# A change to a kernel

A Trainium2 kernel in Tile. Each change is traced through the code before it is run; then its result is given, and at the end why.

## The inputs

From the reference program:

~~~python
D_MODEL = 1024
BATCH = 1
SEQ = 1024
DEPTH = 2
N_A = DEPTH // 2
N_B = DEPTH - N_A
CHUNK = 128
D_GATE = D_MODEL
N_GROUPS = 8
GROUP_DIM = D_GATE // N_GROUPS
N_HEADS = 8
HEAD_DIM = 64
V_DIM = 2 * HEAD_DIM
QK_WIDTH = N_HEADS * 2 * HEAD_DIM
V_WIDTH = N_HEADS * V_DIM
Q_BLOCK = 128
D_FF = int(math.ceil(8 * D_MODEL / 3 / 256) * 256)
EPS = 1e-6
kernel_name = "yoco_gmlp_diffattn_alibi_swiglu"
_drawn_inputs = setup_inputs
def setup_inputs(seed: int = 0) -> dict:
    key = jax.random.key(seed)
    ks = jax.random.split(key, 20)
    f32 = jnp.float32
    def w(k, shape, fan_in):
        return jax.random.normal(k, shape, f32) * (fan_in ** -0.5)
    def gain(k, shape):
        return 1.0 + 0.05 * jax.random.normal(k, shape, f32)
    return {
        "x": jax.random.normal(ks[0], (BATCH, SEQ, D_MODEL), f32),
        "a_norm": gain(ks[1], (N_A, D_MODEL)),
        "a_w_in": w(ks[2], (N_A, D_MODEL, 2 * D_GATE), D_MODEL),
        "a_v_norm": gain(ks[3], (N_A, D_GATE)),
        "a_w_sp": w(ks[4], (N_A, N_GROUPS, CHUNK, CHUNK), CHUNK),
        "a_b_sp": 1.0 + 0.1 * jax.random.normal(ks[5], (N_A, N_GROUPS, CHUNK), f32),
        "a_w_out": w(ks[6], (N_A, D_GATE, D_MODEL), D_GATE),
        "ffn_norm": gain(ks[7], (DEPTH, D_MODEL)),
        "ffn_w_gu": w(ks[8], (DEPTH, D_MODEL, 2 * D_FF), D_MODEL),
        "ffn_w_down": w(ks[9], (DEPTH, D_FF, D_MODEL), D_FF),
        "kv_norm": gain(ks[10], (D_MODEL,)),
        "kv_w": w(ks[11], (D_MODEL, QK_WIDTH + V_WIDTH), D_MODEL),
        "b_norm": gain(ks[12], (N_B, D_MODEL)),
        "b_w_q": w(ks[13], (N_B, D_MODEL, QK_WIDTH), D_MODEL),
        "b_lambda": 0.1 * jax.random.normal(ks[14], (N_B, 4, HEAD_DIM), f32),
        "b_subln": gain(ks[15], (N_B, V_DIM)),
        "b_w_o": w(ks[16], (N_B, V_WIDTH, D_MODEL), V_WIDTH),
        "final_norm": gain(ks[17], (D_MODEL,)),
    }
def setup_inputs(seed=0):
    import zlib
    import numpy as np
    out = dict(_drawn_inputs(seed))
    spreads = {}
    factors = {'b_norm': 2.912}
    for name, (base, spread) in spreads.items():
        noise = np.random.default_rng([zlib.crc32(name.encode()), seed]).standard_normal(out[name].shape)
        drawn = base * np.exp(spread * noise) if base else spread * noise
        out[name] = __import__('jax').numpy.asarray(drawn.astype(out[name].dtype))
    for name, factor in factors.items():
        out[name] = (out[name] * factor).astype(out[name].dtype)
    return out
~~~

## The kernel

This version passes the check below. Parts that the changes do not touch are left out, as marked.

~~~python
import math
from contextlib import ExitStack, contextmanager
import concourse.bass as bass
import concourse.tile as tile
from concourse import mybir
from concourse.masks import make_identity
from concourse._compat import with_exitstack
F32 = mybir.dt.float32
F32R = mybir.dt.float32r
BF16 = mybir.dt.bfloat16
AF = mybir.ActivationFunctionType
ALU = mybir.AluOpType
PSUM = bass.MemoryType.PSUM
P = 128
D = 1024
S = 1024
KD = D // P
NT = S // P
# ... lines 19 to 26 left out
class Tensor:
    def __init__(self, tc, engine):
        self.tc, self.engine, self.kept = tc, engine, None
# ... lines 30 to 33 left out
    def _keep(self, i):
        if self.kept is not None:
# ... lines 36 to 38 left out
    def note(store, name, i):
        store.setdefault(name, []).append(i.ins)
    @contextmanager
    def keep(self, store, name):
        before = self.kept
# ... lines 44 to 48 left out
        line = [i for n in names for i in store[n]]
# ... lines 50 to 53 left out
def trunk(ctx, tc, out, x, a_norm, w_z, w_u, gv, w_spT, b_sp, w_out, ffn_norm, w_gu, w_down,
          kv_norm, w_k, w_v, b_norm, w_q, b_lambda, b_subln, w_o, final_norm):
    nc = tc.nc
    V, A, G = nc.vector, nc.scalar, nc.gpsimd
    T = Tensor(tc, nc.tensor)
    def pool(stack, name, bufs=1, **kw):
        return stack.enter_context(tc.tile_pool(name=name, bufs=bufs, reuse_waits="tile", **kw))
    def right(stack, name, bufs=1):
        return pool(stack, name, bufs, side="right")
# ... lines 63 to 74 left out
    A.activation(dump, mhalf, AF.Gelu_apprx_tanh)
    def col(ap, n, name):
# ... lines 77 to 83 left out
    def new_x(src=None):
        ts = [xs.tile([P, D], F32, name="x", tag="xs") for _ in range(NT)]
        ts = ts[4:] + ts[:4]
        for t in range(NT):
            if src is not None:
                nc.sync.dma_start(out=ts[t], in_=src[t])
# ... lines 90 to 96 left out
    HALF = (slice(0, 512), slice(512, 1024))
    marks = {}
    class Norm:
        def __init__(self, c, acc, sq):
            self.c, self.n, self.acc, self.sq, self.parts = c, c.stop - c.start, acc, sq, []
        def add(self, x, last=False):
            part = self.acc if not self.parts else self.sq()
            A.activation(part, x[:, self.c], AF.Square)
# ... lines 105 to 108 left out
        def finish(self, col, row, name=None):
            nt = self.n // P
            with T.keep(line, name and name + ("col",)):
                for j in range(nt):
                    for i, p in enumerate(self.parts):
                        T.matmul(col[:, j:j + 1], p[:, j * P:j * P + P], mean, start=i == 0, stop=i == len(self.parts) - 1)
            m = sm.tile([P, 4], F32, name="nm4")
            i = V.tensor_scalar(m[:, :nt], col[:, :nt], EPS, None, ALU.add)
            if name:
                T.note(line, name + ("mean",), i)
            r = sm.tile([P, 4], F32, name="nr4")
            marks["pow"] = G.tensor_tensor(r[:, :nt], m[:, :nt], mhalf.broadcast_to([P, nt]), op=ALU.pow).ins
            with T.keep(line, name and name + ("row",)):
                for j in range(nt):
                    T.transpose(row[:, j * P:j * P + P], r[:, j:j + 1].broadcast_to([P, P]), ident)
            return r
    def scale(x, c, row, gain=None):
        n = c.stop - c.start
        if gain is None:
            return V.tensor_tensor(x[:, c], x[:, c], row[:, :n], op=ALU.mult)
        return V.scalar_tensor_tensor(x[:, c], x[:, c], gain, row[:, :n], ALU.mult, ALU.mult)
    def split(hi, lo, src):
        A.copy(hi, src)
        return V.tensor_tensor(lo, src, hi.bitcast(F32), op=ALU.subtract)
# ... lines 133 to 139 left out
    class Pieces:
        def __init__(self, raw_pool, raw_tag, w_pools, pattern):
            self.raw, self.raw_tag, self.w, self.pattern, self.n = raw_pool, raw_tag, w_pools, pattern, 0
        def __call__(self, ap, gain=None, raw=None, parts=1):
            if raw is None:
                raw = self.raw.tile([P, 1024], F32, name="raw", tag=self.raw_tag)
            for c in (slice(0, 512), slice(512, 1024)) if parts == 2 and gain is None else (slice(0, 1024),):
# ... lines 147 to 151 left out
            if gain is None:
                for i in range(parts):
                    c = slice(i * 1024 // parts, (i + 1) * 1024 // parts)
                    split(hi[:, c], lo[:, c], raw[:, c])
            elif gain.shape[1] == 2:
                for k in range(2):
                    c = slice(k * 512, k * 512 + 512)
                    A.activation(hi[:, c], raw[:, c], AF.Copy, scale=gain[:, k:k + 1])
                    i = V.scalar_tensor_tensor(lo[:, c], raw[:, c], gain[:, k:k + 1], hi[:, c].bitcast(F32), ALU.mult, ALU.subtract)
                    T.note(line, ("vlo", self.n), i)
            else:
                v = raw.rearrange("p (k c) -> p k c", c=P)
                G.tensor_tensor(v, v, gain.unsqueeze(2).broadcast_to([P, KD, P]), op=ALU.mult)
                for i in range(parts):
                    c = slice(i * 1024 // parts, (i + 1) * 1024 // parts)
                    split(hi[:, c], lo[:, c], raw[:, c])
# ... lines 168 to 175 left out
    line = {}
    def proj_rows(mmp, hT, get_piece, ncb, post, name, skip=0):
        hi, lo = hT
        for cb in range(ncb):
            ws = [get_piece(cb, kp) for kp in range(4)]
            for t in range(0 if cb else skip, NT):
                h, c = t // 4, slice((t % 4) * P, (t % 4) * P + P)
                ps = mmp.tile([P, 512], F32, name="mm")
# ... lines 184 to 193 left out
    xscr = [tc.dram_tile([NT, P, D], F32, name=f"xscr{i}") for i in range(4)]
# ... lines 195 to 197 left out
    def ffn_up(entry, layer, ascr):
        with ExitStack() as st:
            xt = entry.xt
            order = (("T1", "T2", "raw0", "raw1", "T4", "s", "fine", "s1", "S", "w1"), ("T3", "B22", "B21", "B11"))
            if layer:
                order = (("w1", "raw1", "raw0", "S", "s1", "fine", "B11", "T1", "T2", "B21"), ("T4", "s", "T3", "B22"))
            ps = {n: (pool, right)[side](st, f"g{n}{layer}", {"w1": 4}.get(n, 1)) for side in range(2) for n in order[side]}
            w1, op, sp, raw1, raw0 = (ps[n] for n in ("w1", "s", "S", "raw1", "raw0"))
            mmp = [pool(st, f"gmm{n}{layer}", 2, space=PSUM) for n in "ZYX"]
            hi, lo = {}, {}
            for n in ("B11", "B21", "T1", "T2", "B22", "T3", "T4"):
                p = ps[n]
                hi[n] = p.tile([P, 4, 512], F32R, name=n + "h")
                lo[n] = p.tile([P, 4, 512], F32R, name=n + "l")
            def put(n, k, src):
                T.note(line, ("lo", layer, n, k), split(hi[n][:, k], lo[n][:, k], src))
            h0, h1 = HALF
            def difference(name, to, a, b):
                T.note(line, ("d", layer) + name, (V if name == ("T2", 3) else G).tensor_tensor(to, a, b, op=ALU.subtract))
                return to
            sources = {
                "B11": lambda k: entry.scale(k, 0), "B21": lambda k: entry.scale(k + 4, 0), "B22": lambda k: xt[k + 4][:, h1],
                "T1": lambda k: difference(("T1", k), xt[k][:, h0], entry.scale(k, 1), xt[k][:, h0]),
                "T2": lambda k: difference(("T2", k), xt[k][:, h0], entry.scale(k + 4, 1), xt[k][:, h0]),
                "T3": lambda k: difference(("T3", k), xt[k][:, h1], xt[k + 4][:, h1], xt[k][:, h1]),
                "T4": lambda k: difference(("T4", k), xt[k][:, h0], xt[k + 4][:, h0], xt[k][:, h0])}
# ... lines 224 to 232 left out
            else:
                T.order(line, [("outlo", 2, 0), ("sum", 0, 0, 0), ("sum", 0, 0, 1), ("outlo", 2, 1), ("sum", 0, 0, 2), ("sum", 0, 0, 3), ("outlo", 2, 2)])
                wl = lambda i: ("outlo", 6, i)
                sc = lambda k: ("scale", 0, 0, k)
                sm_ = lambda m: ("sum", 0, 1, m)
                b = lambda n, k: ("lo", 0, n, k)
# ... lines 239 to 248 stand in the diff
                    with T.keep(line, name + (k,)):
                        T.matmul(ps, w[:, 0, k], hi[b][:, k], start=start and k == 0, stop=False, skip_group_check=not start)
                        T.matmul(ps, w[:, 0, k], lo[b][:, k], start=False, stop=False, skip_group_check=not start)
                        T.matmul(ps, w[:, 1, k], hi[b][:, k], start=False, stop=k == 3, skip_group_check=not start)
            def snap(name, src):
                r = op.tile([P, 512], F32, name=name)
                A.copy(r, src)
                return r
            def sums(j, gu):
                raw = (raw1 if n_raw[0] % 2 else raw0).tile([P, 2, 2, 4, P], F32, name="graw")
                n_raw[0] += 1
# ... lines 260 to 262 left out
                T.note(line, ("S1", layer, j, gu), G.tensor_tensor(s1, a21, a22, op=ALU.add))
                T.note(line, ("S2", layer, j, gu), G.tensor_tensor(s2, s1, a11, op=ALU.subtract))
                T.note(line, ("S3", layer, j, gu), G.tensor_tensor(a21, a11, a21, op=ALU.subtract))
                return a11, a12, a22, s1, s2, a21, s4
            def sum4(j, gu, a12, s2, s4):
                T.note(line, ("S4", layer, j, gu), G.tensor_tensor(s4, a12, s2, op=ALU.subtract))
            def silu(c):
                A.activation(c, c, AF.Silu)
            def store(ch, h, g, u, to=None):
                to = g if to is None else to
                (V if to is g and ch in (0, NF // 2) else G).tensor_tensor(to, g, u, op=ALU.mult)
                nc.sync.dma_start(out=ascr[ch, :, h * 512:h * 512 + 512], in_=to)
            def unit(gu, res):
                def product(ps, src, b, start):
                    multiply(ps, weight(src, ("w", layer, 0, gu, b)), b, start, (layer, 0, gu, b))
                a11, a12, a22, s1, s2, s3, s4 = sums(0, gu)
                Z, Y, X = (p.tile([P, 512], F32, name="mm") for p in mmp)
# ... lines 280 to 283 left out
                T.note(line, ("c11", layer, 0, gu), V.tensor_tensor(c11, c11, Y, op=ALU.add))
# ... lines 285 to 301 left out
            def finer(n):
                src = [xt[k + (0 if n == "T4" else 4)][:, h1 if n == "B22" else h0] for k in range(4)]
# ... lines 304 to 306 left out
                def room(i):
                    f[i] = halves(op.tile([P, 512], F32, name=next(names)) if n == "T4" else xt[i][:, h1])
                def total(i, x, y):
                    for k in range(2):
                        T.note(line, ("f", layer, n), G.tensor_tensor(f[i][:, k], x(k), y(k), op=ALU.subtract))
                def parts(i):
# ... lines 313 to 319 left out
                    split(*o[i], f[i])
                q0, q1 = slice(0, 256), slice(256, 512)
                for i in range(3):
                    room(i)
                total(0, lambda k: src[k][:, q1], lambda k: src[k][:, q0])
                total(2, lambda k: src[k + 2][:, q1], lambda k: src[k][:, q1])
                total(1, lambda k: src[k + 2][:, q1], lambda k: f[0][:, k])
                if n == "T4":
                    parts(0)
                room(3)
                total(3, lambda k: src[k + 2][:, q0], lambda k: f[1][:, k])
# ... lines 331 to 334 left out
            class Finer:
                def __init__(self, j, n, ag, au, room, end=None):
                    self.j, self.n, self.ag, self.au = j, n, ag, au
                    x, z = room[:, 0:256], room[:, 256:512]
                    self.ps = {1: x, 6: x, 7: x, 4: x, 5: z, 3: z, 2: z if end is None else end}
                    self.starts = (2, 1) if end is None else (1,)
                    a11, a12, a21, a22 = (t[:, i:i + 2] for t in (ag, au) for i in (0, 2))
                    self.s1 = ps["s1"].tile([P, 2, P], F32, name="s1")
                    G.tensor_tensor(self.s1, a21, a22, op=ALU.add)
                    w = weight(ag, ("w", layer, j, n, 1))
                    self.w = {1: w[:, :, 0:2], 2: w[:, :, 2:4]}
                    G.tensor_tensor(a21, a11, a21, op=ALU.subtract)
                    G.tensor_tensor(a11, self.s1, a11, op=ALU.subtract)
                    G.tensor_tensor(a12, a12, a11, op=ALU.subtract)
# ... lines 349 to 364 left out
            class Pair:
                def __init__(self, j):
                    self.j, self.s, self.c, self.ps, self.f = j, [sums(j, gu) for gu in range(2)], {}, {}, {}
                    for gu, (_, a12, _, _, s2, _, s4) in enumerate(self.s):
                        sum4(j, gu, a12, s2, s4)
# ... lines 370 to 382 left out
                def add(self, name, c, src, first=False):
                    if first and name not in self.c:
                        self.c[name] = op.tile([P, 512], F32, name="c" + name)
                    t = self.c[name][:, c]
                    if first:
                        A.copy(t, src)
                    else:
                        V.tensor_tensor(t, t, src, op=ALU.add)
                def plain(self, gu, i):
                    a11, _, _, s1, s2, s3, _ = self.s[gu]
                    src, b = {1: (a11, "B11"), 5: (s1, "T1"), 6: (s2, "T2"), 7: (s3, "T3")}[i]
                    at = (gu, "Z" if i == 5 else "X")
                    if i in (1, 5):
                        self.ps[at] = mmp[0 if i == 5 else 2].tile([P, 512], F32, name="mm")
                    to = self.ps[at]
                    multiply(to, weight(src, ("w", layer, self.j, gu, b)), b, i in (1, 5), (layer, self.j, gu, b))
# ... lines 399 to 411 left out
                    else:
                        self.store("21")
                def store(self, n):
                    j, h = {"11": (0, 0), "12": (0, 1), "21": (1, 0), "22": (1, 1)}[n]
                    store(self.j + j * (NF // 2), h, self.c[n + "0"], self.c[n + "1"], self.c[n + "1"] if n == "12" else None)
                def fine(self, n, i):
                    if i == 2:
                        (_, a12g, a22g, *_, s4g), (_, a12u, a22u, *_, s4u) = self.s
                        name, ag, au = {"a": ("B21", a12g, a12u), "b": ("T4", a22g, a22u), "c": ("B22", s4g, s4u)}[n]
                        room = entry.row(0) if n == "c" else mmp[1].tile([P, 512], F32, name="mm")
                        self.f[n] = Finer(self.j, name, ag, au, room, self.ps[0, "Z"][:, 0:256] if n == "c" else None)
                    to = self.f[n](i)
                    r = {"a": "11", "b": "21", "c": "12"}[n]
                    c0, c1 = slice(0, 256), slice(256, 512)
                    if i == 2:
                        if n == "c":
                            self.add("120", slice(0, 512), self.ps[0, "Z"])
                        else:
                            self.add(r + "0", c0, to, n == "b")
# ... lines 431 to 445 left out
            first = [unit(0, g), unit(1, u)]
            names = entry.names
            for b in ("B11", "B21", "T1", "T2"):
                for gu in range(2):
                    with tc.high_priority(offset=2 * AHEAD):
                        next(first[gu])
                    names += [(layer, 0, gu, b, k) for k in range(4)]
            for n, at in zip(("col", "row"), ((1, "B11", 0), (1, "B11", 2)) if layer else ((1, "B11", 1), (1, "B11", 3))):
                names.insert(names.index((layer, 0, *at)) + 1, (f"x{layer}", 1, n))
            T.order(line, names)
            for n in ("T3", "B22", "T4"):
                for k in range(4):
                    put(n, k, sources[n](k))
                for gu in range(2):
                    next(first[gu], None)
# ... lines 461 to 478 left out
            for c in (c11, c22, c12):
                A.activation(c, c, AF.Silu)
            c21 = op.tile([P, 512], F32, name="c210")
            A.activation(c21, X, AF.Silu)
# ... lines 483 to 486 left out
            first = "g1 u1 g5 g6 b2 g7 b1 a2 u6 a1 u5 b5 c2 c1 a5 b6 c5 b3 e0 u7 a6 a3 c6 b7 c3 a7 b4 e1 c7 a4"
# ... lines 488 to 490 left out
            for j in range(1, NF // 2):
                now = Pair(j)
                ready = j > 1
                for name in (first if j == 1 else final if j == NF // 2 - 1 else usual).split():
# ... lines 495 to 504 left out
    def ffn_down(layer, ascr, xscr, ending):
        half = NF // 2
        groups = ((0, 5), (5, 6))
        with ExitStack() as st:
            def padding(floats):
                pool(st, f"dpad{floats}{layer}").tile([P, floats], F32, name="pad")
            if layer:
                t2_p = right(st, f"dt2{layer}")
                padding(1536)
                np_ = pool(st, f"dn{layer}", 2)
                cp = pool(st, f"comb{layer}", 3)
                padding(256)
                t0_p = pool(st, f"dt0{layer}")
                t1_p = pool(st, f"dt1{layer}")
            else:
                np_ = right(st, f"dn{layer}", 2)
                cp = right(st, f"comb{layer}", 3)
                t0_p = pool(st, f"dt0{layer}")
                t1_p = pool(st, f"dt1{layer}")
                t2_p = pool(st, f"dt2{layer}")
                padding(4864)
            t3_p = pool(st, f"dt3{layer}")
            psp = [[pool(st, f"dps{i}{m}{layer}", 1, space=PSUM) for m in range(4)] for i in range(2)]
            last_load = [None]
            def load(g, j0, n):
                ts = [p.tile([P, 6, k, 512], F32, name=f"t{i}") for i, (p, k) in enumerate(((t0_p, 2), (t1_p, 2), (t2_p, 2), (t3_p, 4)))]
                for q, part, h in ((0, 0, 0), (1, 0, 1), (3, 1, 1), (2, 1, 0)):
                    step = 3 if g or q else 1
                    for i in range(0, n, step):
# ... lines 534 to 536 left out
                        for slot, src in enumerate((ascr[c], w_down[layer, c])):
                            last_load[0] = nc.sync.dma_start(out=ts[q][:, i:e, slot], in_=src[:, :, hs].rearrange("n p c -> p n c"))
                return ts
            def operands(pairs, name, keep=False):
                ops = []
                more = t1_p.tile([P, 3, 2, 2, 512], F32R, name="more", tag="t1") if keep else None
                for i, r in enumerate(pairs):
                    o = more[:, i] if keep and i < 3 else cp.tile([P, 2, 2, 512], F32R, name="comb")
                    A.copy(o[:, 0], r)
                    i = V.tensor_tensor(o[:, 1], r, o[:, 0].bitcast(F32), op=ALU.subtract)
                    T.note(line, name + ("lo",), i)
                    ops.append(o)
                return ops
            def multiply(ps, ops, a_first, start, c=slice(0, 512), whole=None, name=None):
                n = len(ops)
                whole = n if whole is None else whole
# ... lines 553 to 566 left out
            def add(ps, half, cb, c=slice(0, 512), after=None, name=None):
                for m in range(4):
                    d = xt[cb * 4 + m][:, half * 512 + c.start:half * 512 + c.stop]
                    i = V.tensor_tensor(d, d, ps[m][:, c], op=ALU.add)
                    if name:
                        T.note(line, ("add", layer, g, name, m), i)
# ... lines 573 to 575 left out
            xt = None
            for g, (j0, n) in enumerate(groups):
                t0, t1, t2, t3 = load(g, j0, n)
                if xt is None:
                    with tc.issue_after(last_load[0].ins):
                        xt = new_x(xscr)
# ... lines 582 to 588 left out
                for i in range(n):
                    T.note(line, pool_turn, G.tensor_tensor(t3[:, i, 2], t1[:, i, 0], t3[:, i, 0], op=ALU.add))
                    T.note(line, pool_turn, G.tensor_tensor(t3[:, i, 3], t1[:, i, 1], t0[:, i, 1], op=ALU.subtract))
                for i in range(n):
                    T.note(line, pool_turn, G.tensor_tensor(t1[:, i, 0], t0[:, i, 0], t1[:, i, 0], op=ALU.subtract))
                product(Z, [t3[:, i, 2:4] for i in range(n)], True, True, 1)
                add(Z, 1, 1)
                for i in range(n):
                    after_lo(1, i, V.tensor_tensor(t0[:, i, 0], t3[:, i, 2], t0[:, i, 0], op=ALU.subtract))
                    after_lo(1, i, V.tensor_tensor(t0[:, i, 1], t3[:, i, 1], t3[:, i, 3], op=ALU.subtract))
                product(X, [t0[:, i] for i in range(n)], True, False, 2)
                add(X, 0, 1)
                for i in range(n):
                    T.note(line, pool_turn, G.tensor_tensor(t3[:, i, 2], t2[:, i, 0], t0[:, i, 0], op=ALU.subtract))
                for i in range(n):
                    T.note(line, pool_turn, G.tensor_tensor(t1[:, i, 1], t3[:, i, 1], t1[:, i, 1], op=ALU.subtract))
                T.order(line, [pool_turn])
                product(Z, [t3[:, i, 1:3] for i in range(n)], False, False, 3)
                for i in range(n):
                    G.tensor_tensor(t3[:, i, 1], t2[:, i, 1], t0[:, i, 1], op=ALU.subtract)
# ... lines 609 to 618 left out
                end = ending(xt, np_, psp[1 - g % 2], t2_p)
                note = lambda half, q=None: lambda k: end.add(half, k, q)
                add(Z, 0, 1, after=note(0), name=3)
# ... lines 622 to 624 left out
                add(Y, 0, 0, after=note(0))
                end.finish(0)
                product(X, [t1[:, i] for i in range(n)], True, False, 5)
                add(X, 1, 1, after=note(1), name=5)
# ... lines 629 to 635 left out
                for q, c in enumerate(end.cols):
                    multiply(X, ops, True, False, c, 0 if q else n - 3, ("down", layer, q))
                    add(X, 1, 0, c, note(1, q), ("last", q))
# ... lines 639 to 642 left out
                if layer:
# ... lines 644 to 653 left out
                    first = line["dscale", 1]
                    T.order({0: line["acc", 1, 1, 2] + first[:2] + line["down", 1, 2, "mean"] + first[2:] + line["dscale", 2]}, [0])
            return xt
    class Ending:
        def __init__(self, xt, pool, psum, place, layer, cols, spill=None, gain=None):
            self.xt, self.psum, self.place, self.layer, self.cols, self.spill, self.gain = xt, psum, place, layer, cols, spill, gain
            self.pool = pool
            if len(cols) > 1:
                y = place.tile([P, len(cols), NT, 256], F32, name="y", tag="t2")
                self.y = [y[:, i] for i in range(len(cols))]
            acc = pool.tile([P, 2, 512], F32, name="acc", tag="acc", bufs=1)
            sq = self.sq = lambda: pool.tile([P, 512], F32, name="sq", tag="sq")
            self.norms, self.rows = [Norm(HALF[0], acc[:, 0], sq)], {}
            for c in cols:
                self.norms.append(Norm(slice(512 + c.start, 512 + c.stop), acc[:, 1, c], lambda n=c.stop - c.start: sq()[:, :n]))
        def add(self, half, k, q=None):
            norms = self.norms[1:] if half else self.norms[:1]
            for j in range(len(norms)) if q is None else [q]:
                n = norms[j]
                if self.spill is not None:
                    marks["spill"] = nc.sync.dma_start(out=self.spill[k, :, n.c], in_=self.xt[k][:, n.c]).ins
                last = half and (k == 3 or len(self.cols) > 1 and k < 4)
                i = n.add(self.xt[k], "part" if k == 3 and q and q == len(self.cols) - 1 else last)
                if half and i:
                    T.note(line, ("acc", self.layer, j, k), i)
            if half == 0 and k == 3:
                marks["first"] = marks.get("spill")
        def finish(self, i):
            banks = (1, 2) if i == 1 and self.spill is None else (0, 3)
            cp, self.rows[i] = (self.psum[b].tile([P, 512], F32, name="dn", tag="d") for b in banks)
            self.norms[i].finish(cp, self.rows[i], ("down", self.layer, i))
        def pregain(self, i, ks):
            for k in ks:
                x = self.xt[k][:, self.norms[i].c]
                A.activation(x, x, AF.Copy, scale=self.gain[:, k:k + 1])
        def scale(self, i):
            c, row = self.norms[i].c, self.rows[i]
            n = c.stop - c.start
            own = () if i else range(NT)
            if self.spill is None and i:
                own = (6, 7)
            if own:
                near = self.sq() if self.spill is not None else self.pool.tile([P, 512], F32, name="near", bufs=1)
                A.copy(near[:, :n], row[:, :n])
            y = self.y[i - 1][:, :, :n] if self.gain is not None and i else None
            for k in range(NT):
                x = self.xt[k][:, c]
                to = x if y is None else y[:, k]
                if k in own:
                    T.note(line, ("gscale", self.layer, i, k), G.tensor_tensor(to, x, near[:, :n], op=ALU.mult))
                elif self.gain is None:
                    V.tensor_tensor(to, x, row[:, :n], op=ALU.mult)
                else:
                    T.note(line, ("dscale", i), V.scalar_tensor_tensor(to, x, self.gain[:, k:k + 1], row[:, :n], ALU.mult, ALU.mult))
                if self.spill is None:
                    if y is None:
                        nc.sync.dma_start(out=out_v[k, :, c], in_=to)
                    elif k % 2:
                        nc.sync.dma_start(out=out_v[k - 1:k + 1, :, c].rearrange("k p s -> p k s"), in_=y[:, k - 1:k + 1])
    class Entry:
        def __init__(self, layer, xt, norms, spill, col, row):
            self.layer, self.xt, self.norms, self.spill, self.col, self.row = layer, xt, norms, spill, col, row
            self.n, self.rows, self.names = [0, 0], {}, []
        def post(self, h, m, ps):
            x = self.xt[m]
            T.note(line, ("sum", self.layer, h, m), V.tensor_tensor(x[:, HALF[h]], x[:, HALF[h]], ps, op=ALU.add))
            nc.sync.dma_start(out=self.spill[m, :, HALF[h]], in_=x[:, HALF[h]])
            self.n[h] += 1
            i = self.norms[h].add(x, last=self.n[h] == KD)
            if self.n[h] == KD:
                T.note(line, ("acc", self.layer, h), i)
        def finish(self, h):
            self.rows[h] = self.row(h)
            self.norms[h].finish(self.col(h), self.rows[h], (f"x{self.layer}", h))
        def scale(self, k, h):
            T.note(line, ("scale", self.layer, h, k), scale(self.xt[k], HALF[h], self.rows[h], fgains[self.layer][:, k:k + 1]))
            return self.xt[k][:, HALF[h]]
    first = ExitStack()
    with ExitStack() as front:
        hp = [right(front, f"hT{h}", 2) for h in (1, 0)][::-1]
        rowp = pool(first, "row0", 2, space=PSUM)
        mmp = pool(front, "mm0", 4, space=PSUM)
        scp = pool(front, "sc0", 1, space=PSUM)
        hT = new_hT(*hp)
        zp = pool(front, "z", 2)
        gp = pool(front, "gmlp")
        wp = pool(front, "w0", 4)
        up = pool(front, "u", 2)
        pool(front, "fpad").tile([P, 512], F32, name="pad")
        tp = pool(front, "gtmp", 2)
        rawp = pool(front, "raw0", 3)
        piece = Pieces(rawp, "raw", [wp], (0,))
        xt = new_x()
        def load_x(k, h):
            nc.sync.dma_start(out=xt[k][:, HALF[h]], in_=x_v[k, :, HALF[h]])
        def split_x(k, h):
            A.activation(hT[0][h][:, k], xt[k][:, HALF[h]], AF.Copy, scale=ag[:, k:k + 1])
            V.scalar_tensor_tensor(hT[1][h][:, k], xt[k][:, HALF[h]], ag[:, k:k + 1], hT[0][h][:, k].bitcast(F32), ALU.mult, ALU.subtract)
        warm = scp.tile([P, 4, 2, P], F32, name="sc")
        for _ in range(40):
            T.matmul(warm[:, 0, 0], junk, junk, start=True, stop=True)
        sq = lambda: up.tile([P, 512], F32, name="sq", tag="u")
        norms = [Norm(HALF[h], tp.tile([P, 512], F32, name=f"acc{h}", tag=("vh", "vl")[h]), sq) for h in range(2)]
        wz = []
        for k in range(KD):
            load_x(k, 0)
            if k == 0:
                ag = col(a_norm, KD, "ag")
            if k % 2 == 0:
                wz.append(piece(w_z[0, k // 2], parts=2))
            split_x(k, 0)
        for k in range(KD):
            norms[0].add(xt[k])
        rz, rrow = [], gp.tile([P, S], F32, name="rrow")
        def rows_of(h):
            c, r = (rowp.tile([P, 512], F32, name="row") for _ in range(2))
            rz.append(norms[h].finish(c, r))
            A.copy(rrow[:, HALF[h]], r)
        rows_of(0)
        for k in range(KD):
            load_x(k, 1)
            split_x(k, 1)
            norms[1].add(xt[k])
        bspb = bcast(gp, b_sp, "bspb")
        gvc = col(gv, KD, "gvc")
        fgains += [col(ffn_norm[layer], KD, f"fgain{layer}") for layer in range(2)]
# ... lines 780 to 786 left out
        split(sp[:, :, 0], sp[:, :, 1], wsp_raw.rearrange("p (g c) -> p g c", c=P))
        z = [zp.tile([P, 4, D], F32, name="z") for _ in range(2)]
        def spatial(h):
            for g in range(H):
# ... lines 791 to 793 left out
                split(vh, vl, z[h][:, :, gs])
# ... lines 795 to 801 left out
        def post_z(cb, t, ps):
            h, cs = t // 4, slice(cb * 512, cb * 512 + 512)
            zt = z[h][:, t % 4]
            A.activation(zt[:, cs], ps, AF.Gelu_apprx_tanh, scale=rz[h][:, t % 4:t % 4 + 1])
            if cb:
# ... lines 807 to 812 left out
                V.tensor_scalar(zt, zt, mv[:, 0:1], r, ALU.subtract, ALU.mult)
                if t % 4 == 3:
                    spatial(h)
        pss = [mmp.tile([P, 512], F32, name="mm") for _ in range(4)]
# ... lines 817 to 827 left out
        proj_rows(mmp, hT, lambda cb, kp: piece(w_z[cb, kp]) if cb else wz[kp], 2, post_z, "z", 4)
        def both_halves(w, act, post):
            order = (4, 5, 6, 7, 0, 1, 2, 3)
            kept = {}
            for h in range(2):
                for n, m in enumerate(order if not h else (3, 2, 1, 0, 7, 6, 5, 4)):
# ... lines 834 to 836 left out
                    ps = mmp.tile([P, 512], F32, name="mm")
# ... lines 838 to 840 left out
        def post_u(h, g, ps):
# ... lines 842 to 844 left out
            A.activation(u, u, AF.Gelu_apprx_tanh)
            G.tensor_tensor(z[h][:, :, gs], z[h][:, :, gs], u.rearrange("p (j c) -> p j c", c=P), op=ALU.mult)
        both_halves(w_u, hT, post_u)
        A.activation(dump, z[1][:, 0, S - P:S - P + 1], AF.Silu)
        w = []
        for p in range(2):
            w.append(hp[0].tile([P, 4, D], F32, name=f"wo{p}", tag="hT"))
            for i in range(4):
                nc.sync.dma_start(out=w[p][:, i], in_=w_out[4 * p + i])
        more = hp[1].tile([P, 4, 2, 4, P], F32, name="more", tag="hT")
        acc = hp[1].tile([P, 2, 512], F32, name="acc", tag="hT")
        norms = [Norm(HALF[h], acc[:, h], sq) for h in range(2)]
        tr = lambda h: rowp.tile([P, 512], F32, name="row")
        to_ffn = Entry(0, xt, norms, xscr[0], tr, tr)
        def tokens(t):
            return t.rearrange("p (j c) -> p j c", c=P)
        a = [[z[h][:, :, (4 * p + i) * P:(4 * p + i + 1) * P] for i in range(4)] for p in range(2) for h in range(2)]
        b = [[tokens(w[p][:, i, HALF[c]]) for i in range(4)] for p in range(2) for c in range(2)]
        a4, b4 = ([more[:, i, n] for i in range(4)] for n in range(2))
        def operands(name, left, right_):
            ops = []
            for i in range(4):
                o = [wp.tile([P, 2, 512], F32R, name=n) for n in ("w_hi", "w_lo")]
                for t, src in zip(o, (left[i], right_[i])):
                    T.note(line, ("outlo", name, i), split(tokens(t[:, 0]), tokens(t[:, 1]), src))
                ops.append(o)
            return ops
        def product(ps, ops, start, name, whole=4):
            order = [(i, m) for i in range(whole) for m in range(4)] + [(i, m) for m in range(4) for i in range(whole, 4)]
            for at, (i, m) in enumerate(order):
                act, wt = ops[i]
                ms = slice(m * P, m * P + P)
                with T.keep(line, ("out", name, at // 4)):
                    T.matmul(ps[m], wt[:, 0, ms], act[:, 0], start=start and i == 0, stop=False, skip_group_check=not start)
                    T.matmul(ps[m], wt[:, 0, ms], act[:, 1], start=False, stop=False, skip_group_check=not start)
                    T.matmul(ps[m], wt[:, 1, ms], act[:, 0], start=False, stop=i == 3, skip_group_check=not start)
        def four():
            s = scp.tile([P, 2, 512], F32, name="sc")
            r = [rowp.tile([P, 512], F32, name="row") for _ in range(2)]
            return r[0], s[:, 0], s[:, 1], r[1]
        def part(ps, h, cb):
            for m in range(4):
                x = xt[4 * cb + m][:, HALF[h]]
                V.tensor_tensor(x, x, ps[m], op=ALU.add)
        def whole(ps, h, cb):
            for m in range(4):
                to_ffn.post(h, 4 * cb + m, ps[m])
        def combine(engine, to, x, y, op=ALU.subtract, after=None):
            for i in range(4):
                o = engine.tensor_tensor(to[i], x[i], y[i], op=op)
                if engine is G:
                    T.note(line, "outsum", o)
                if after is not None:
                    T.order({0: line["outlo", after, i][-1:] + [o.ins]}, [0])
        X = [mmp.tile([P, 512], F32, name="mm") for _ in range(4)]
# ... lines 900 to 911 left out
        combine(V, a[0], a4, a[0], after=2)
        combine(V, b[0], b[3], b4, after=2)
# ... lines 914 to 925 left out
        to_ffn.finish(0)
# ... lines 927 to 931 left out
        to_ffn.finish(1)
        names = [("out", n, i) for n in (5, 6) for i in range(4)]
        for i, n in enumerate(("col", "row")):
            names.insert(names.index(("out", 5, 1 + i)) + 1, ("x0", 0, n))
        to_ffn.names = names
    ffn_up(to_ffn, 0, ascr[0])
    first.close()
    xt = ffn_down(0, ascr[0], xscr[0], lambda *a: Ending(*a, 0, [slice(0, 512)], spill=xscr[1]))
    second = ExitStack()
    po_p = pool(second, "po", 1, space=PSUM)
    with ExitStack() as mid:
        hp = (pool(mid, "hTa", 2), right(mid, "hTb", 2))
        wq_p = right(mid, "wqk", 4)
        kvg = col(kv_norm, KD, "kvg")
        bg = col(b_norm, KD, "bg")
        with ExitStack() as att:
            mmp = pool(att, "mm1", 2, space=PSUM)
            trp = pool(att, "tr1", 2, space=PSUM)
            scp = pool(att, "sc1", 3, space=PSUM)
            xn = new_hT(*hp)
            with ExitStack() as st:
                wva = pool(st, "wva", 4)
                rawp = pool(st, "rawv", 2)
                piece = Pieces(rawp, "raw", [wva, pool(st, "wvb", 2)], (0, 0, 0, 0, 1, 1))
                tp = pool(st, "kvtmp", 2)
                for h in range(2):
                    with tc.high_priority(offset=h * AHEAD // 2):
                        for k in range(KD):
                            split(xn[0][h][:, k], xn[1][h][:, k], xt[k][:, HALF[h]])
                def post_v(cb, t, ps):
                    vt = tp.tile([P, 4, 2, P], F32R, name="vt")
                    split(vt[:, :, 0], vt[:, :, 1], ps.rearrange("p (h c) -> p h c", c=P))
                    G.dma_start(out=vscr[cb * 4:cb * 4 + 4, :, t].rearrange("h p c -> p h c"), in_=vt.rearrange("p h a c -> p h (a c)"))
                def v_piece(cb, kp):
                    with tc.issue_after(marks["spill" if cb else "first"]):
                        return piece(w_v[cb, kp], kvg[:, 2 * kp:2 * kp + 2])
                proj_rows(mmp, xn, v_piece, 2, post_v, "v")
                steps = [("product", 0, 1, 5, i) for i in range(6)]
                steps[3:3] = [("down", 0, 0, "col")]
                steps[6:6] = [("down", 0, 0, "row")]
                steps += [("down", 0, 0, i) for i in range(6)]
                steps += [("v", 0, 0, 0), ("v", 0, 0, 1), ("down", 0, 1, "col"), ("v", 0, 1, 0), ("down", 0, 1, "row"), ("v", 0, 1, 1)]
# ... lines 974 to 989 left out
            A.activation(le, ls, AF.Exp)
            nlam = const.tile([P, 1], F32, name="nlam")
            V.tensor_tensor(nlam, le[:, 1:2], le[:, 0:1], op=ALU.subtract)
            V.tensor_scalar(nlam, nlam, -LAM_INIT, None, ALU.add)
            sub = col(b_subln, 1, "sub")
            subg = const.tile([P, 1], F32, name="subg")
            V.tensor_scalar(subg, sub, 1.0 - LAM_INIT, None, ALU.mult)
            def proj_stream():
                for h in range(H):
                    K = [kp_.tile([P, S], F32R, name=f"K{m}") for m in range(2)]
                    Vt = kp_.tile([P, NT, 2 * P], F32R, name="Vt")
                    nc.gpsimd.dma_start(out=Vt, in_=vscr[h])
                    Q = []
                    heads.append((K, Vt, Q))
                    for part in range(4):
# ... lines 1005 to 1007 left out
                        ps = mmp.tile([P, 512], F32, name="mm")
# ... lines 1009 to 1016 left out
                        for m in range(2):
                            own, oth = slice(m * 64, m * 64 + 64), slice(64 - m * 64, 128 - m * 64)
                            if not kind:
                                A.copy(K[m][own, hs], ps[own])
                                V.tensor_tensor(K[m][oth, hs], ps[own], K[m][own, hs].bitcast(F32), op=ALU.subtract)
                            else:
                                A.activation(q[m][own, 0], ps[own], AF.Copy, scale=0.125)
                                V.scalar_tensor_tensor(q[m][own, 1], ps[own], 0.125, q[m][own, 0].bitcast(F32), ALU.mult, ALU.subtract)
                                if h < H - 1:
                                    G.dma_start(out=q[m][oth], in_=q[m][own])
                                else:
                                    A.activation(q[m][oth, 0], ps[own], AF.Copy, scale=0.125)
                                    V.scalar_tensor_tensor(q[m][oth, 1], ps[own], 0.125, q[m][own, 0].bitcast(F32), ALU.mult, ALU.subtract)
# ... lines 1030 to 1033 left out
            def get_w(h, kind):
                if h < H and (h, kind) not in weights:
                    src, g = ((w_k, kvg), (w_q, bg))[kind]
                    with tc.issue_after(marks["spill"]):
                        weights[h, kind] = piece(src[h], g)
# ... lines 1039 to 1042 left out
            def bias_of(h):
                if biases[h] is None:
# ... lines 1045 to 1055 left out
            class Block:
                shared = {}
                def __init__(self, h, qb):
                    self.h, self.qb, self.half, self.qq = h, qb, qb // 4, qb % 4
                    self.L = (qb + 1) * P
                    self.E = [None, None]
                    if self.qq == 0:
                        Block.shared[h, self.half] = (op.tile([P, 4, P], F32, name="on"), sm.tile([P, 4], F32, name="s0"),
                                                      sm.tile([P, 4], F32, name="so"))
                    self.on4, self.s0, self.so = Block.shared[h, self.half]
                def scores(self, m):
                    K, _, Q = heads[self.h]
# ... lines 1068 to 1077 left out
                        self.s1 = sm.tile([P, 1], F32, name="s1", tag="s_s1")
# ... lines 1079 to 1084 left out
                    for a, b in cuts:
# ... lines 1086 to 1090 left out
                        V.tensor_tensor_reduce(out=Em[:, a:b], in0=ps[:, :b - a], in1=bias[:, S - L + a:S - L + b],
                                               scale=-1.0, scalar=BIG if nm is None else nm,
                                               op0=ALU.add, op1=ALU.min, accum_out=nm2)
                        nm = nm2
                    A.activation(Em[:, :L], Em[:, :L], AF.Exp, scale=-1.0, bias=nm, accum_out=acc)
# ... lines 1096 to 1102 left out
                def transposes(self):
                    self.aT = []
                    nblk = self.qb + 1
                    for j in range(0, nblk, 4):
                        nb = min(4, nblk - j)
                        ps = trp.tile([P, 512], F32, name="tr")
# ... lines 1109 to 1113 left out
                        A.copy(ah[:, :n], ps[:, :n])
                        V.tensor_tensor(al[:, :n], ps[:, :n], ah[:, :n].bitcast(F32), op=ALU.subtract)
                        self.aT.append((ah, al, nb))
                def values(self):
                    Vt = heads[self.h][1]
                    po = po_p.tile([P, 512], F32, name="po")
# ... lines 1120 to 1126 left out
                    A.copy(on, po[:, P:2 * P])
                    V.tensor_tensor(on, on, po[:, :P], op=ALU.add)
                    A.activation(junk[:, :P], on, AF.Square, accum_out=self.so[:, self.qq:self.qq + 1])
                def norm(self):
# ... lines 1131 to 1136 left out
                    for qq in range(4):
                        A.activation(on4[:, qq], on4[:, qq], AF.Copy, scale=r[:, qq:qq + 1])
                def output(self, direct=None):
                    oT = trp.tile([P, 512], F32, name="tr")
# ... lines 1141 to 1148 left out
                    A.activation(oh, oT, AF.Copy, scale=subg)
                    V.scalar_tensor_tensor(ol, oT, subg, oh.bitcast(F32), ALU.mult, ALU.subtract)
# ... lines 1151 to 1161 left out
            def out_stream():
                xa = [kp_.tile([P, 2, 512], F32, name=f"xa{m}", tag=f"K{m}") for m in range(2)]
                n = 0
                for cb in range(2):
                    for m in range(4 * cb, 4 * cb + 4):
                        for h in range(2):
                            xb = xa[n % 2][:, (n // 2) % 2]
                            n += 1
                            nc.sync.dma_start(out=xb, in_=xscr[1][m, :, HALF[h]])
                            ps = mmp.tile([P, 512], F32, name="mm")
# ... lines 1172 to 1178 left out
                            nc.sync.dma_start(out=xscr[2][m, :, HALF[h]], in_=xb)
# ... lines 1180 to 1183 left out
            def fill(n, h):
                for _ in range(n):
# ... lines 1186 to 1188 left out
            with tc.manual_schedule(engines=MANUAL):
# ... lines 1190 to 1239 left out
                for _, b in todo:
                    b.output()
            xt = new_x()
            for h in range(2):
                for m in range(KD):
                    nc.sync.dma_start(out=xt[m][:, HALF[h]], in_=xscr[2][m, :, HALF[h]])
# ... lines 1246 to 1252 left out
            norms = [Norm(HALF[h], acc[:, h], sq) for h in range(2)]
            to_ffn = Entry(1, xt, norms, xscr[3], lambda h: trp.tile([P, 512], F32, name="tr"),
                           lambda h: po_p.tile([P, 512], F32, name="po"))
            names = []
            for h in range(2):
# ... lines 1258 to 1261 left out
                for m in range(KD):
                    ps = (mmp, trp)[m % 2].tile([P, 512], F32, name=("mm", "tr")[m % 2])
# ... lines 1264 to 1266 left out
                    to_ffn.post(h, m, ps)
                    if h and m == 1:
                        to_ffn.finish(0)
                    if (h, m) == (0, 3):
                        A.activation(dump, xt[m][:, :1], AF.Silu)
            to_ffn.finish(1)
            for i, n in enumerate(("col", "row")):
                names.insert(names.index(("x1", 1, 1 + i)) + 1, ("x1", 0, n))
            to_ffn.names = names
    ffn_up(to_ffn, 1, ascr[1])
    second.close()
    fg = col(final_norm, KD, "fg")
    ffn_down(1, ascr[1], xscr[3], lambda *a: Ending(*a, 1, [slice(0, 256), slice(256, 512)], gain=fg))
def _layout(i):
    import numpy as np
    def rows(w):
        n = w.shape[1] // 512
        return w.reshape(4, 2, P, n, 512).transpose(3, 0, 2, 1, 4).reshape(n, 4, P, 1024)
    def cols(w):
        n = w.shape[1] // P
# ... lines 1287 to 1302 left out
def kernel(**inputs):
# ... lines 1304 to 1307 left out
    aps = {n: nc.dram_tensor("in_" + n, a.shape, mybir.dt.from_np(a.dtype), kind="ExternalInput").ap()
# ... lines 1309 to 1314 left out
~~~

## The check

Each version is built for the chip and then run in the instruction-level simulator with its race detector on. The run must end, and the outputs must be finite and agree with the reference within bounds. A version can fail by a data race, a semaphore race, a deadlock, NaN or inf, wrong values, a read of memory that it has not written, or a refusal by the build. The simulator fills memory that was never written with NaN and refuses most reads of bytes that still belong to an earlier tile. Tile gives a tile its slot at its first write; tiles of one tag take their slots in the order in which the code first writes them, while other ready work may be reordered; a deadlock over slots is found when the kernel is built. The race detector takes semaphore waits and drains, with what follows from them, as order. Queue order serves between TensorE's matmuls and transposes, except in the row-tile case below; on another engine it does not order a compute instruction's write after an earlier compute instruction's read, whatever the distance. It also counts as data races, when nothing orders them, two engines on one PSUM bank and 32-partition quadrant, reads included; two matmuls from different row tiles of one tiling mode into one bank and quadrant; and two Pool instructions in which different Q7 cores both read or both write the same 16 partitions, the cores being counted from each operand's start partition. A wait on an engine's compute instruction covers its earlier compute instructions. Most reads of SBUF or PSUM bytes last written under another tensor's name are refused, padding included.

## Change 1, to the kernel above

~~~diff
--- before.py
+++ after.py
@@ -239,10 +239,20 @@
                 T.order(line, [wl(0), wl(1), sm_(4), sm_(5), sc(0), sm_(6), sc(1), sm_(7), sc(2), sc(3), wl(2), wl(3), sc(4), sc(5),
                                b("B11", 0), b("B11", 1), sm_(0), sc(6), b("B11", 2), sm_(1), sc(7), b("B11", 3), sm_(2),
                                b("B21", 0), sm_(3), b("B21", 1), ("acc", 0, 1), b("B21", 2), b("B21", 3)])
-            n_raw = [0]
+            n_raw, n_stage = [0], [0]
+            spare = pool(st, "spare", 1, space=PSUM) if layer else None
+            def stage():
+                n_stage[0] += 1
+                return spare.tile([P, 512], F32, name="near") if layer and n_stage[0] % 2 else entry.row(0)
             def weight(src, name):
                 w = w1.tile([P, 2, *src.shape[1:]], F32R, name="wg")
-                T.note(line, name, split(w[:, 0], w[:, 1], src))
+                if name[1] == layer and name[2] == 0:
+                    T.note(line, name, split(w[:, 0], w[:, 1], src))
+                    return w
+                near = stage().rearrange("p (k c) -> p k c", c=P)[:, :src.shape[1]]
+                A.copy(near, src)
+                A.copy(w[:, 0], src)
+                T.note(line, name, V.tensor_tensor(w[:, 1], near, w[:, 0].bitcast(F32), op=ALU.subtract))
                 return w
             def multiply(ps, w, b, start, name):
                 for k in range(4):
~~~

### Trace

1. The diff, in order.
 - `n_raw, n_stage = [0], [0]` adds a Python counter, one per `ffn_up` call.
 - `spare = pool(st, "spare", 1, space=PSUM) if layer else None` adds one PSUM bank, in layer 1 only.
 - `stage()` returns a `[P, 512]` F32 tile. In layer 1, odd counts come from `spare` and even counts from `entry.row(0)`. In layer 0 every count uses `entry.row(0)`.
 - `weight` keeps the old `split` for `name[2] == 0`. Otherwise ScalarE copies `src` into `near` and into `w[:, 0]`, and VectorE subtracts `w[:, 0]` from `near` into `w[:, 1]`.

2. Which calls take the new path? Names are `("w", layer, 0, gu, b)` in `unit` and `("w", layer, self.j, gu, b)` or `("w", layer, j, n, 1)` in `Pair` and `Finer`. The loop `for j in range(1, NF // 2)` gives j ≥ 1, so every weight of a `Pair` or `Finer` that is printed is staged. The counter is still 0 when j = 1 starts.

3. Are the new operands legal? `A.copy(near, src)` writes fp32 from SBUF to PSUM, which the Trainium skill's PSUM page allows for ScalarE with 4-byte dtypes. The VectorE subtraction has one PSUM input, `near`, and one SBUF input, `w[:, 0]`; the limit of one PSUM tensor input is kept. GpSimd never touches `near`.

4. Shapes and values. `near` is `[P, 4, P]` cut to `src.shape[1]`: 4 for `a11` and its peers, 2 for `s1` in `Finer`. Either matches `w[:, 0]`. The fp32 copy loses no bits, so `near - hi` equals the old `src - hi`. Each byte read is written first by `A.copy(near, src)`, under the same tile. No numeric fault here.

5. Does PSUM have room? In layer 1 the `att` pools are closed, and `po_p` on `second` holds 1 bank. `gmmZ`, `gmmY` and `gmmX` take 2 each, so 6, and `spare` takes 1: 8 of 8. In layer 0 `rowp` (2 banks, on `first`) plus 6 makes 8, and no `spare` is made. Both fit.

6. Does `entry.row(0)` have another user at this time? `fine` says `room = entry.row(0) if n == "c" else mmp[1].tile(...)`. For "c" the room comes from the very pool that now serves even stages. In layer 0 the pool is `rowp` with 2 slots. In layer 1 the entry's row function is `lambda h: po_p.tile([P, 512], F32, name="po")`, and `po_p = pool(second, "po", 1, space=PSUM)` has one slot. Both kinds of tile have the name "po", so they share the tag and that slot.

7. How long does the "c" room live? `Finer` sets `self.ps = {1: x, 6: x, 7: x, 4: x, 5: z, 3: z, 2: ...}` with x and z the halves of `room`. For "c", `end` is given, so product 2 goes into the Z tile and the room is first written by product 1. It is then written by 5, 6, 3, 7 and 4. The j = 1 order is `"... c2 c1 a5 b6 c5 b3 e0 u7 a6 a3 c6 b7 c3 a7 b4 e1 c7 a4"`. The room holds the slot from `c1` at least until `c7` has finished and its result has been read.

8. Which stages fall between? `u7` is `plain(1, 7)`, and its line `multiply(to, weight(src, ...), ...)` surely calls `weight`. The body of `Finer.__call__` is left out. `__init__` makes only `self.w = {1: ..., 2: ...}` and prepares `s1`, the new `a21`, `a11` and `a12` as plain F32 for products 5, 6, 7 and 3. Those need F32R high and low parts, which the printed code makes for weights in `weight`. So `a5 b6 c5 b3 a6 a3 c6 b7 c3 a7 b4 c7` bring further calls, whether each product has its own or two share one.

9. A hand run for layer 1, j = 1, one call per new product: g1 = 1 (spare), u1 = 2 (po), g5 = 3, g6 = 4, b2 = 5, g7 = 6, a2 = 7, u6 = 8, u5 = 9, b5 = 10 (po), c2 = 11 (spare). `c1` then writes the room into po. Next a5 = 12 takes po. Its `A.copy(near, src)` needs a slot that is not free before the end of `c7`. Calls alternate, so any two consecutive calls in the stretch include one on po, and a different grouping in the unseen body only moves the point.

10. Can the blocked stage simply wait until "c" ends? The weight behind `a5` would feed a matmul that the code issues before `c5`, `c6` and `c7`. The `Tensor` wrapper and `T.keep` point to a kept TensorE order, though the method bodies are left out. If it is kept, `c7` waits for `a5`, `a5` for its weight, the weight for the po slot, and the slot for `c7`. Without that order, later po stages still queue behind in first-write order. A "c" product whose own weight lands on an even count then closes the same cycle: its matmul writes the room, and the room must be released before its staging can begin. Avoiding both would need every weight of `c5`, `c6`, `c3` and `c7` to fall on an odd count.

11. Can a different engine order help? The slot's release needs every access of the room to finish. `spare` serves only odd counts, and `po_p` has no second buffer. Moving ready ScalarE or VectorE work earlier frees nothing.

12. Layer 0 by the same test: `rowp` has two slots. The room holds one, and each stage, freed after its VectorE read, reuses the other. The residue of `rows[0]` and `rows[1]` ends with the `scale` calls that feed j = 0. No cycle is seen there.

13. Races: each `near` has its own bank, and the ScalarE write and VectorE read of it are ordered by the tile dependency. The slot cycle is met at build time, before any run. Space, operand rules and values all close, so the forecast is a slot deadlock in layer 1, between the "c" room and the staging tiles in the one-buffer `po` pool. The doubt left is in the unseen `Finer.__call__` and `Tensor` bodies.

Verdict before the run: it deadlocks (chance of passing: 6 in 100).

### Result

The version deadlocked.

~~~text
DeadlockException: Deadlock detected!
Tile graw_15385 (needed by I-15386, InstDMACopy from kernel.py::270) is waiting for a slot of tag 'graw' (without tag= or offset=, a tile's tag is its name) of pool 'graw01' (bufs=1); all of that tag's slots are held by graw_14920.
Tile graw_15393 (needed by I-15394, InstDMACopy from kernel.py::270) is waiting for a slot of tag 'graw' (without tag= or offset=, a tile's tag is its name) of pool 'graw11' (bufs=1); all of that tag's slots are held by graw_14928.
Tile s1_15201 (needed by I-15202, InstTensorTensor from kernel.py::353) is waiting for a slot of tag 's1' (without tag= or offset=, a tile's tag is its name) of pool 'gs11' (bufs=1); all of that tag's slots are held by s1_15124.
Tile po_15226 (needed by I-15227, InstTensorCopy from kernel.py::253) is waiting for a slot of tag 'po' (without tag= or offset=, a tile's tag is its name) of pool 'po' (bufs=1); all of that tag's slots are held by po_15200.
If the tiles on a line above must be live at the same time, raise bufs= for their tag or give some of them another tag.
  line 1321, in kernel: with tile.TileContext(nc, schedule_with_timeline_sim=True) as tc:
~~~

## Trying a fix

Step 9 found it: po_15226, waiting at line 253, `A.copy(near, src)`, is a staging tile; po_15200, created just before s1_15201, is the "c" room in pool 'po' (bufs=1). s1_15201, graw_15385 and graw_15393 likely queue behind that. Layer 1 staging must leave `po`.

~~~diff
--- before.py
+++ after.py
@@ -240,9 +240,8 @@
                                b("B11", 0), b("B11", 1), sm_(0), sc(6), b("B11", 2), sm_(1), sc(7), b("B11", 3), sm_(2),
                                b("B21", 0), sm_(3), b("B21", 1), ("acc", 0, 1), b("B21", 2), b("B21", 3)])
-            n_raw, n_stage = [0], [0]
+            n_raw = [0]
             spare = pool(st, "spare", 1, space=PSUM) if layer else None
             def stage():
-                n_stage[0] += 1
-                return spare.tile([P, 512], F32, name="near") if layer and n_stage[0] % 2 else entry.row(0)
+                return spare.tile([P, 512], F32, name="near") if layer else entry.row(0)
             def weight(src, name):
                 w = w1.tile([P, 2, *src.shape[1:]], F32R, name="wg")
~~~

Every layer 1 stage now uses `spare`, freed by its own VectorE subtraction and independent of the "c" room. PSUM stays at 1 + 6 + 1 = 8 banks. Layer 0 keeps `rowp`, where the room already leaves one staging slot, and no layer 0 tile appears in the message. The risk is one buffer instead of two: a left-out VectorE order against the code's order could deadlock again, and races were not yet checked. Passing is likely. Chance of passing: 77 in 100.

The patched version passed the check.

The run confirms that layer 1 staging can use `spare` alone: the build orders every instruction and the outputs pass. It was not run on a chip. The patch cures the fault, since `po` now holds no staging tile in `ffn_up`. It gives up the second staging bank of layer 1, and with it the overlap of two `near` tiles. Layer 0 still stages beside the room in two-slot `rowp`, which passes and needs no mending. The left-out `Finer.__call__` remains unseen. The try set `s1_15201` behind the fault; its wait is likely a link of the cycle itself, as the hindsight explains.

## Why change 1 failed

The rule is that tiles of one tag take slots in the order the code first writes them, and that a tile gives its slot back after its last use. The order comes from the check's statement, and the message shows which tiles still hold their slots.

Before the change, `weight` called `split` straight from `src` and drew no PSUM tile. In the `Pair` stretch the printed code then drew from `entry.row` only for the "c" room, so no product that the room's release depends on had to wait for that slot while the room held it.

On a chip. The build stops while the instructions are being ordered, so no program exists and nothing reaches a chip.

The trace in hindsight. The forecast was right. Steps 6 to 9 decided it: the room and the even stages share the one-slot `po`, and the hand count puts `a5` on an even number. Step 10 left out a link that the message shows, the single slot of `gs11`. With it the cycle likely closes without the TensorE order that step 10 looked for: the stage of `a5` likely has to read the old `s1` before the "c" sum can be written, and `c5` likely needs that sum. Steps 8 to 10 rested on the unseen `Finer.__call__` and `Tensor` bodies. All four waits are on layer 1 pools or `po`, which agrees with step 12, and the patched version passed with layer 0 as it was.

To carry over. When a change draws short-lived staging tiles from a tag whose slots can all be held by long-lived tiles, list the stages that come between the first write and the last use of those tiles, and check whether their release depends on such a stage, also through other tags whose slots can all be held, such as `s1`.
